# A change to a kernel

A Trainium2 kernel in raw Bass. Each change is traced through the code before it is run; then its result is given, and at the end why.

## The inputs

From the reference program:

~~~python
D_MODEL = 1024
BATCH = 1
SEQ = 2048
DEPTH = 1
MIX_WIDTH = D_MODEL
ATTN_WIDTH = MIX_WIDTH // 2
SSM_WIDTH = MIX_WIDTH - ATTN_WIDTH
N_ATTN_HEADS = 4
ATTN_HEAD_DIM = ATTN_WIDTH // (2 * N_ATTN_HEADS)
ATTN_VALUE_DIM = 2 * ATTN_HEAD_DIM
Q_BLOCK = 128
SSM_GROUP = 16
N_SSM_GROUPS = SSM_WIDTH // SSM_GROUP
SSM_STATE = 64
DT_MIN = 1e-3
DT_MAX = 1e-1
N_EXPERT_GROUPS = 4
EXPERTS_PER_GROUP = 8
N_EXPERTS = N_EXPERT_GROUPS * EXPERTS_PER_GROUP
TOP_K_INNER = 2
EXPERT_FF = 512
MOE_BLOCK = 128
IN_COLS = 3 * ATTN_WIDTH + SSM_WIDTH
RMS_EPS = 1e-6
kernel_name = "hymba_diffattn_s5_hiermoe_block"
~~~

The reference program's inputs, by name, type and shape:

~~~text
x: float32 [1, 2048, 1024]
norm_attn: float32 [1, 1024]
w_in: float32 [1, 1024, 2048]
lambda_q1: float32 [1, 64]
lambda_k1: float32 [1, 64]
lambda_q2: float32 [1, 64]
lambda_k2: float32 [1, 64]
attn_subln: float32 [1, 128]
ssm_lam_re: float32 [1, 32, 64]
ssm_lam_im: float32 [1, 32, 64]
ssm_log_dt: float32 [1, 32]
ssm_b_re: float32 [1, 32, 64, 16]
ssm_b_im: float32 [1, 32, 64, 16]
ssm_c_re: float32 [1, 32, 16, 64]
ssm_c_im: float32 [1, 32, 16, 64]
ssm_d: float32 [1, 32, 16]
w_glu: float32 [1, 512, 512]
b_glu: float32 [1, 512]
ssm_norm: float32 [1, 512]
w_out: float32 [1, 1024, 1024]
norm_moe: float32 [1, 1024]
w_router_group: float32 [1, 1024, 4]
b_router_group: float32 [1, 4]
w_router_expert: float32 [1, 1024, 32]
b_router_expert: float32 [1, 32]
w_gate: float32 [1, 32, 1024, 512]
w_up: float32 [1, 32, 1024, 512]
w_down: float32 [1, 32, 512, 1024]
norm_final: float32 [1024]
~~~

## The kernel

This version passes the check below. Parts that the changes do not touch are left out, as marked.

~~~python
from contextlib import ExitStack, contextmanager
import math
import numpy as np
import concourse.bass as bass
import concourse.mybir as mybir
F32 = mybir.dt.float32
I32 = mybir.dt.int32
F32R = mybir.dt.float32r
ALU = mybir.AluOpType
ACT = mybir.ActivationFunctionType
AX = mybir.AxisListType
P = 128
SEQ = 2048
D = 1024
KT = D // P
NT = SEQ // P
HEADS = 4
HD = 64
VD = 128
# ... lines 20 to 27 left out
BANK = 512
EPS = 1e-6
SLOPES = [2.0 ** (-8.0 * (h + 1) / HEADS) for h in range(HEADS)]
# ... lines 31 to 67 left out
        self.at = at = Placed(nc)
# ... lines 69 to 120 left out
def norm_project_prepare(nc, ident, r8, shared, a, d):
# ... lines 122 to 130 left out
    with ExitStack() as ctx:
        U = shared.U
        sb = Row(shared.at, 160, 206.5)
        at = lambda *args: shared.at(*args)[0]
        sem = ctx.enter_context(phase_semaphores(nc))
        bank = [ctx.enter_context(nc.psum_tensor(f"a_bank{i}", [P, BANK], F32)) for i in range(8)]
# ... lines 137 to 139 left out
        gain = uf[:, 5 * D:6 * D]
        raw_a = at("w_in_raw", [P, 4, SW], 144)
        raw = (raw_a[:], uf[:, 6 * D:8 * D].rearrange("p (k n) -> p k n", k=4))
        whi, wlo = at("w_in_hi", [P, 2, KT, SW], 32, F32R), at("w_in_lo", [P, 2, KT, SW], 64, F32R)
        ht = at("hT_parts", [P, RING, 2, BANK], 96, F32R)
        ev = at("proj_out", [P, 4, BANK], 152)
        qk_out = at("qk_out", [P, 8, BANK], 144)
# ... lines 147 to 198 left out
        batch_at_tile = {i + 1: b for b, i in enumerate(w_at_tile)}
        batch_at_unit = {w_at_unit(b) + 3: b for b in range(WITH_TILE, NHB)}
        with nc.Block() as block:
            @block.sync
            def _(sp):
# ... lines 204 to 212 left out
                sp.dma_start(gain, a["norm_attn"].to_broadcast([P, D])).then_inc(gain_in, 16)
# ... lines 214 to 272 left out
                for r, name in enumerate(("w1", "w2")):
                    sp.dma_start(shared.mats[:, 0, 0, r, first], d[name][0][:, first]).then_inc(shared.w_first, 16)
                sp.wait_ge(table_stored, 64)
                for r, name in enumerate(("cos", "sin")):
# ... lines 277 to 283 left out
                for r, name in enumerate(("q", "q2")):
                    sp.dma_start(shared.mats[:, 0, 1, r, first], d[name][0][:, first].rearrange("p g k c -> p g (k c)")).then_inc(shared.q_first, 16)
                for r, name in enumerate(("w1", "w2")):
                    sp.dma_start(shared.mats[:, 0, 0, r, later], d[name][0][:, later]).then_inc(shared.batch_in[0], 16)
                for r, name in enumerate(("cos", "sin")):
                    sp.dma_start(shared.tables[:, 0, r, later], d[name][0][:, later]).then_inc(shared.batch_in[0], 16)
                for r, name in enumerate(("q", "q2")):
# ... lines 291 to 293 left out
            def _(pool):
# ... lines 295 to 299 left out
                for v, halves in enumerate((("ssm_c_re", "ssm_c_im"), ("ssm_c_im", "ssm_c_re"))):
                    for half, name in enumerate(halves):
# ... lines 302 to 311 left out
                for b in range(NHB):
# ... lines 313 to 322 left out
                    if b == 2:
                        for n, name in enumerate(("lambda_q1", "lambda_k1", "lambda_q2", "lambda_k2")):
# ... lines 325 to 330 left out
            def _(act):
                act.preload_act_table(ACT.Sqrt)
                def square(i):
# ... lines 334 to 336 left out
                    act.activation(xn[:, i % 2], x[:, i % 3], ACT.Square, accum_out=ss[:, i:i + 1]).then_inc(sq_done, 1)
# ... lines 338 to 340 left out
                def w_hi(slot, half, loaded):
                    act.wait_ge(raw_in[half], 16 * loaded)
                    act.activation(whi[:, slot, 4 * half:4 * half + 4], raw[half], ACT.Copy).then_inc(whi_done, 1)
                def rows_hi(i):
                    for h in range(2):
# ... lines 346 to 349 left out
                        act.activation(ht[:, 2 * (i % 4) + h, 0], bank[h][:], ACT.Copy).then_inc(hT_hi, 1)
                def out(n):
# ... lines 352 to 354 left out
                    act.activation(ev[:, n % 4], bank[4 + n % 3][:], ACT.Copy).then_inc(ev_done, 1)
# ... lines 356 to 359 left out
                def parameters():
                    act.wait_ge(par_T, 1)
                    step = Step(act, par_T_used)
                    step(act.activation(sm[:, 1:3, :], bank[7][:, 0:2 * NG].rearrange("p (a g) -> p a g", a=2), ACT.Copy))
                    c1v, c2v = (bank[2 + i][:].rearrange("p (g c) -> p g c", g=NG) for i in range(2))
                    step(act.activation(C1[0:NS], c1v[0:NS], ACT.Copy))
                    step(act.activation(C1[NS:P], c1v[NS:P], ACT.Copy, scale=-1.0))
                    step(act.activation(C2[:], c2v, ACT.Copy, scale=-1.0))
# ... lines 368 to 370 left out
                def batch(b):
# ... lines 372 to 375 left out
                    act.activation(W1[:], v, ACT.Copy).then_inc(wT_used, 1)
                    act.activation(W2[:, :, 0:NS], v[:, :, NS:P], ACT.Copy).then_inc(wT_used, 1)
                    act.activation(W2[:, :, NS:P], v[:, :, 0:NS], ACT.Copy, scale=-1.0).then_inc(wT_used, 1)
                def hi_out(n):
# ... lines 380 to 385 left out
                    elif m < 4:
# ... lines 387 to 390 left out
                    act.activation(qk_out[:, hi_slot(n)].bitcast(F32R), bank[4 + n % 3][:], ACT.Copy,
                                   scale=HD ** -0.5 / SLOPES[h] if is_q(n) else 1.0).then_inc(ev_done, 1)
                def parts_store(n):
# ... lines 394 to 396 left out
                    for part, s in enumerate((hi_slot(n), lo_slot(n))):
# ... lines 398 to 439 left out
            def _(dve):
                step = Step(dve, prep)
                s = lambda k: sm[:, k, :]
                def norm(i):
                    dve.wait_ge(sq_done, i + 1)
                    dve.tensor_scalar(rstd[:, i:i + 1], ss[:, i:i + 1], 1.0 / D, EPS, ALU.mult, ALU.add).then_inc(rstd_step, 1)
                    dve.wait_ge(sqrt_done, i + 1)
                    dve.reciprocal(rstd[:, i:i + 1], rstd[:, i:i + 1]).then_inc(rstd_step, 1)
                    dve.wait_ge(rstd_step, 2 * i + 2)
                    if i == 0:
                        dve.wait_ge(gain_in, 16)
                    dve.scalar_tensor_tensor(xn[:, i % 2], x[:, i % 3], rstd[:, i:i + 1], gain,
                                             ALU.mult, ALU.mult).then_inc(xn_done, 1)
# ... lines 453 to 512 left out
                def turn(src, out, cos, sin, t):
                    step(dve.tensor_tensor(out, src, cos, ALU.mult))
                    step(dve.tensor_tensor(t, src, sin, ALU.mult))
                    step(dve.tensor_tensor(out[:, 0], out[:, 0], t[:, 1], ALU.subtract))
                    step(dve.tensor_tensor(out[:, 1], out[:, 1], t[:, 0], ALU.add))
                def powers():
                    k = 1
                    while k < CH:
                        by = [r[:, :, k].rearrange("p (o g q) -> p o g q", o=1, q=1).to_broadcast([P, 2, NG, k]) for r in (PR, PI)]
                        t = tmp[:, 0:2 * NG * k].rearrange("p (r g k) -> p r g k", r=2, g=NG)
                        turn(pw[:, :, :, 1:k + 1], pw[:, :, :, k + 1:2 * k + 1], by[0], by[1], t)
# ... lines 524 to 546 left out
                def level(table, e, gs, n):
# ... lines 548 to 550 left out
                    turn(table[:, :, :, 0:k], table[:, :, :, k:2 * k], by[0], by[1], t)
# ... lines 552 to 590 left out
                def prepare_at_tile(i):
                    if i == 1:
                        steps_of_time()
                    elif i == 2:
                        angles()
                    elif i == 3:
                        inputs()
                    elif i == 4:
                        inputs_scaled()
                    elif i == 5:
                        powers()
                    elif i == 6:
                        anchors(range(0, 4))
                    elif i == 7:
                        anchors(range(4, 8))
                    elif i == 8:
                        anchors(range(8, 10))
                        first_levels()
                    elif i == 9:
                        matrices_w(0)
                        matrices_q(0)
                    elif i == 10:
                        levels(0, range(3, 7))
                    elif i == 11:
                        levels_end(0)
                        matrices_w(1)
                    elif i == 12:
                        matrices_q(1)
                    elif i == 13:
                        levels(1, range(3, 7))
                    elif i == 14:
                        levels_end(1)
                def prepare_at_unit(n):
# ... lines 624 to 628 left out
                    elif part == 1:
                        matrices_q(b)
                    elif part == 2:
# ... lines 632 to 634 left out
                def lambda_at_unit(n):
# ... lines 636 to 640 left out
                    elif n == P1 + 29:
                        exact_exp(step, dve, ls[:, 1], ls[:, 0], ls[:, 2], ls[:, 3], smi[:, 0:2])
                    elif n == P1 + 30:
# ... lines 644 to 646 left out
                norm(0)
# ... lines 648 to 650 left out
                norm(1)
                for i in range(NT):
# ... lines 653 to 657 left out
                    if i + 2 < NT:
                        norm(i + 2)
# ... lines 660 to 677 left out
            def _(pe):
                def rows_T(i):
# ... lines 680 to 683 left out
                    for h in range(2):
                        for k in range(4):
                            last = pe.transpose(bank[h][:, k * P:(k + 1) * P], xn[:, i % 2, 4 * h + k:D:KT], ident[:])
                        last.then_inc(hT_psum, 1)
                def parameters():
                    pe.wait_ge(param_in, 16 * 8)
                    for r in range(2):
                        pe.transpose(bank[7][:, r * NG:(r + 1) * NG], lamin[:, r].rearrange("g h n -> g (h n)"),
                                     ident[0:NG, 0:NG])
                    for v in range(2):
                        for b in range(NB):
                            last = pe.transpose(bank[2 + v][:, b * P:(b + 1) * P], cin[:, v, b].rearrange("p h n -> p (h n)"), ident[:])
                    last.then_inc(par_T, 1)
                def batch(b):
# ... lines 698 to 702 left out
                    for g in range(HB):
                        last = pe.transpose(bank[2 + b % 2][:, g * P:(g + 1) * P],
                                            Wn[:, g].rearrange("p i c -> p (i c)"), ident[:])
# ... lines 706 to 762 left out
                for n in range(P1, UNITS):
# ... lines 764 to 768 left out
                    elif j == 6:
                        columns((n, n + 1))
def s5_groups(nc, ident, r8, shared, a, d):
    NP = NG // 2
    with ExitStack() as ctx:
        U, M, Tb = shared.U, shared.taps, shared.tables
        Wb, Qb = shared.mats[:, :, 0], shared.mats[:, :, 1]
        sb, sb_low = Row(shared.at, 128, 144), Row(shared.at, 96, 112)
        sem = ctx.enter_context(phase_semaphores(nc))
        bank = [ctx.enter_context(nc.psum_tensor(f"b_bank{i}", [P, BANK], F32)) for i in range(8)]
# ... lines 779 to 792 left out
        with nc.Block() as block:
            @block.sync
            def _(sp):
                for b in range(1, NB):
                    if b >= 2:
                        sp.wait_ge(y_done, 4 * (b - 1))
                    for r, name in enumerate(("w1", "w2")):
                        sp.dma_start(Wb[:, b % 2, r], d[name][b]).then_inc(batch_in[b % 2], 16)
                    for r, name in enumerate(("cos", "sin")):
                        sp.dma_start(Tb[:, b % 2, r], d[name][b]).then_inc(batch_in[b % 2], 16)
                    for r, name in enumerate(("q", "q2")):
# ... lines 804 to 848 left out
            def _(act):
# ... lines 850 to 855 left out
                def regroup(p):
                    if p >= 3:
                        act.wait_ge(uT, p - 2)
                    act.activation(Ut[:, p % 3].rearrange("m e t c -> m t e c"),
                                   U[:, :, :, 2 * p * GC:2 * (p + 1) * GC].rearrange("m h j (e c) -> m (h j) e c", e=2),
                                   ACT.Copy).then_inc(regrouped, 1)
                regroup(0)
                regroup(1)
                for p in range(NP):
                    if p + 2 < NP:
                        regroup(p + 2)
                    if p == 6:
                        act.wait_ge(w_glu_in, 16)
                        act.activation(shared.w_glu_hi[:], shared.w_glu[:], ACT.Copy).then_inc(w_hi_done, 1)
# ... lines 870 to 872 left out
                    act.activation(Ug[:, p % 3], bank[p % 2][:].rearrange("p (g m) -> p g m", g=2), ACT.Copy).then_inc(ug_ready, 1)
# ... lines 874 to 878 left out
            def _(pe):
                def u_T(p):
# ... lines 881 to 883 left out
                    for e in range(2):
                        for h in range(2):
                            last = pe.transpose(bank[p % 2][:, e * NCH + h * P:e * NCH + (h + 1) * P],
                                                Ut[:, p % 3, e, CH * h:CH * (h + 1)].rearrange("m j c -> m (j c)"), ident[:])
                    last.then_inc(uT, 1)
                def states(p):
# ... lines 890 to 892 left out
                    elif p == 2 or p % 4 == 0:
# ... lines 894 to 930 left out
def s5_gate(nc, ident, ones, shared, srs, a, d):
    HALF = CH
    with ExitStack() as ctx:
        Y, ramp = shared.U, shared.ramp
        at = lambda *args: shared.at(*args)[0]
        sb = Row(shared.at, 188, 206.5)
        sem = ctx.enter_context(phase_semaphores(nc))
        bank = [ctx.enter_context(nc.psum_tensor(f"g_bank{i}", [P, BANK], F32)) for i in range(8)]
        yT, yT_hi, yT_lo = at("yT", [P, 4, SEQ], 32), at("yT_hi", [P, 4, SEQ], 96, F32R), at("yT_lo", [P, 4, SEQ], 64, F32R)
# ... lines 940 to 945 left out
        ssmT = at("ssmT", [P, 2, 4, BANK], 128)
# ... lines 947 to 953 left out
        glu_done, sig_done, gated, squared, added, scaled, sum_done, sum_used = (
            sem(n) for n in ("glu_done", "sig_done", "gated", "squared", "added", "scaled", "sum_done", "sum_used"))
        part = lambda t, n: t[:].rearrange("p k (h m j) -> p k h m j", h=2, j=CH)[:, :, n // CH, :, n % CH]
        turned = lambda n: bank[n % 4][:].rearrange("p (k m) -> p k m", k=4)
        with nc.Block() as block:
            @block.sync
            def _(sp):
# ... lines 961 to 971 left out
                for t in range(4):
                    sp.wait_ge(scaled, 4 * (t + 1))
# ... lines 974 to 977 left out
            def _(pool):
# ... lines 979 to 981 left out
                pool.iota(ti, pattern=[[1, SEQ]], base=-(SEQ - P), channel_multiplier=-1).then_inc(ramp_step, 1)
# ... lines 983 to 985 left out
                pool.affine_select(out=t, in_=t, pattern=[[-1, SEQ]], compare_op=ALU.is_ge,
                                   fill=-BIG, base=SEQ - P, channel_multiplier=1).then_inc(ramp_step, 1)
                pool.wait_ge(ramp_step, 3)
            @block.scalar
            def _(act):
                def columns(n):
                    act.wait_ge(yT_psum, n + 1)
                    if by_act(n):
                        act.activation(part(yT, n), turned(n), ACT.Copy).then_inc(yT_act, 1)
                        act.activation(part(yT_hi, n), turned(n), ACT.Copy).then_inc(hi_done, 1)
                    else:
                        act.wait_ge(yT_dve, dve_before(n + 1))
                        act.activation(part(yT_hi, n), part(yT, n), ACT.Copy).then_inc(hi_done, 1)
# ... lines 999 to 1002 left out
                for n in range(16):
# ... lines 1004 to 1006 left out
                    act.activation(sg[:, n % 2], bank[4 + n % 3][:], ACT.Sigmoid, bias=bg[:, n % 4:n % 4 + 1]).then_inc(sig_done, 1)
# ... lines 1008 to 1011 left out
            def _(dve):
# ... lines 1013 to 1029 left out
                for n in range(16):
# ... lines 1031 to 1033 left out
                    if n >= 2:
                        dve.wait_ge(scaled, n - 1)
# ... lines 1036 to 1045 left out
                    dve.tensor_scalar(ssmT[:, t % 2, oc], z[:, n % 2], gg[:, oc:oc + 1], None, ALU.mult).then_inc(scaled, 1)
# ... lines 1047 to 1059 left out
            def _(pe):
                def columns(n):
# ... lines 1062 to 1066 left out
                    for k in range(4):
                        last = pe.transpose(bank[n % 4][:, k * P:(k + 1) * P], Y[:, n // CH, n % CH, k * P:(k + 1) * P], ident[:])
# ... lines 1069 to 1090 left out
                    if n < 4:
                        columns(HALF + 2 * n)
                        columns(HALF + 2 * n + 1)
                    if n % 4 == 1 and t:
                        sums(t - 1)
# ... lines 1096 to 1109 stand in the diff
        sem = ctx.enter_context(phase_semaphores(nc))
        bank = [ctx.enter_context(nc.psum_tensor(f"c_bank{i}", [P, BANK], F32)) for i in range(8)]
# ... lines 1112 to 1118 stand in the diff
        aT = at("map_T", [P, 2, BANK], 100)
        o = at("o_head", [P, 2, NT, VD], 184)
        oss = sb("o_sumsq", [P, 2, NT])
        neg_lam, gain = shared.lam[:, 0:1], shared.lam[:, 1:2]
        qk_in = [sem(f"qk_in{c}") for c in range(4)]
        v_in = [sem(f"v_in{i}") for i in range(2)]
        wo_in = sem("w_out_in")
        qk_done, scored, maxed, exped, inv_done, scale_step, mixed = (
# ... lines 1127 to 1132 stand in the diff
                top, low = slice(0, HD), slice(HD, P)
                def source(name, part, h, c):
                    return d[name][part, h].rearrange("(m p) t -> p m t", m=2)[:, :, c * BANK:(c + 1) * BANK]
                def load_q(h, c):
                    for rows, part in ((top, 0), (low, 1)):
# ... lines 1138 to 1142 left out
                def load_v(h):
                    sp.dma_start(v[h % 2][:], d["v"].rearrange("(t p) c -> p t c", p=P)[:, :, h * VD:(h + 1) * VD]
# ... lines 1145 to 1150 left out
                for h in range(1, HEADS):
                    for c in range(4):
                        sp.wait_ge(qk_done, 2 * pairs_before[NT * (h - 1) + GRP * (c + 1)])
# ... lines 1154 to 1156 left out
                        if c == 1:
                            if h >= 2:
                                sp.wait_ge(pv_chunk, pairs_before[NT * (h - 1)])
                            load_v(h)
                    for c in range(1, 4):
                        load_k(h, c)
                sp.wait_ge(wo_in, 16)
            @block.vector
# ... lines 1165 to 1172 stand in the diff
                        x0 = c * BANK + SEQ - P - P * i
# ... lines 1174 to 1180 stand in the diff
                    dve.tensor_reduce(nm[:, s], mx[:, s, :, 0:nch], AX.X, ALU.max, negate=True).then_inc(maxed, 1)
                def mix(u):
                    s, L = u % SLOTS, width(u)
                    dve.wait_ge(exped, 2 * (u + 1))
                    if u >= SLOTS:
                        dve.wait_ge(o_sq, u - SLOTS + 1)
                    dve.reciprocal(ri[:, s], rs[:, s]).then_inc(inv_done, 1)
# ... lines 1188 to 1198 stand in the diff
                    r = oss[:, h % 2].rearrange("p (t o) -> p t o", o=1).to_broadcast([P, NT, VD])
                    dve.tensor_tensor(o[:, h % 2], o[:, h % 2], r, ALU.mult).then_inc(fin_dve, 1)
                for n in range(UN + 1):
                    if n < UN:
                        score(n)
# ... lines 1204 to 1210 stand in the diff
                def exp(u, m):
# ... lines 1212 to 1218 stand in the diff
                    w = min(BANK, width(u) - c * BANK)
                    act.wait_ge(mapT, n + 1)
                    if n >= 2:
                        act.wait_ge(pv_chunk, n - 1)
                    act.activation(aT[:, n % 2, 0:w], bank[4 + n % 2][:, 0:w], ACT.Copy).then_inc(aT_ready, 1)
                def rows_out(u):
                    h, i = u // NT, u % NT
                    act.wait_ge(inv_done, u + 1)
# ... lines 1227 to 1262 stand in the diff
                    h, i = u // NT, u % NT
                    if c == 0 and i % GRP == 0:
                        if u == 0:
                            pe.wait_ge(shared.first_qk_in, 96)
                        else:
                            pe.wait_ge(qk_in[i // GRP], 96 * (h if i == 0 else h + 1))
                    n = pairs_before[u] + c
                    w = min(BANK, width(u) - c * BANK)
                    if n >= 2:
                        pe.wait_ge(scored, 2 * (n - 1))
                    for m in range(2):
                        qt, out = q_of(i // GRP)[:, m, i % GRP * P:(i % GRP + 1) * P].bitcast(F32R), bank[2 * (n % 2) + m][:, 0:w]
                        pe.matmul(out, qt, k_of(4 * h + c, 0)[:, m, 0:w].bitcast(F32R), start=True, stop=False)
                        pe.matmul(out, qt, k_of(4 * h + c, 1)[:, m, 0:w].bitcast(F32R), start=False, stop=True).then_inc(qk_done, 1)
# ... lines 1277 to 1289 stand in the diff
                    w = min(BANK, width(u) - c * BANK) // P
                    pe.wait_ge(aT_ready, n + 1)
                    if c == 0 and u % NT == 0:
                        pe.wait_ge(v_in[h % 2], 16 * (h // 2 + 1))
                    if c == 0 and u >= 2:
                        pe.wait_ge(o_used, u - 1)
# ... lines 1296 to 1330 stand in the diff
    with ExitStack() as ctx:
        hTl = under("h2T_lo")
        sb = lambda name, shape, dt=F32: ctx.enter_context(nc.sbuf_tensor(name, shape, dt))
        sem = ctx.enter_context(phase_semaphores(nc))
        bank = [ctx.enter_context(nc.psum_tensor(f"d_bank{i}", [P, BANK], F32)) for i in range(8)]
# ... lines 1336 to 1345 left out
        gain = sb("gain_moe", [P, D])
# ... lines 1347 to 1362 left out
        GR = 4
        of = lambda t: slice(t % GR * P, (t % GR + 1) * P)
# ... lines 1365 to 1367 left out
        with nc.Block() as block:
            @block.sync
            def _(sp):
# ... lines 1371 to 1379 left out
                sp.dma_start(gain[:], a["norm_moe"].to_broadcast([P, D])).then_inc(gain_in, 16)
# ... lines 1381 to 1404 left out
            def _(act):
                def mix_hi(i):
                    if i >= 2:
                        act.wait_ge(mm_done, 2 * (i - 1))
                    act.activation(mh[:, i % 2, 0:4], oT[:, :, i * P:(i + 1) * P], ACT.Copy).then_inc(mh_done, 1)
                    act.wait_ge(ssm_in[i % 2], 16 * (i // 2 + 1))
                    act.activation(mh[:, i % 2, 4:KT], ssm[:, i % 2], ACT.Copy).then_inc(mh_done, 1)
                act.activation(srs[:], srs[:], ACT.Sqrt).then_inc(ssm_root, 1)
                mix_hi(0)
                for n, (ks, cols) in enumerate(quarter):
# ... lines 1415 to 1417 left out
                    act.activation(woh[:, ks, cols], wo[n // 2][:, ks], ACT.Copy).then_inc(woh_done, 1)
                act.wait_ge(wr_in, 64)
                act.activation(wr2[:, :, 0:W], wr[:], ACT.Copy).then_inc(wr2_hi, 1)
                act.wait_ge(wol_done, 4)
                def h2_hi(t):
                    for h in range(2):
# ... lines 1424 to 1426 left out
                        act.activation(hTh[:, 4 * h:4 * h + 4, of(t)], bank[4 + h][:].rearrange("p (k t) -> p k t", k=4), ACT.Copy
                                       ).then_inc(hTh_done, 1)
                def logits_out(g):
# ... lines 1430 to 1433 left out
                    act.activation(logits_T[:, cols], bank[6][0:2 * W, cols], ACT.Copy).then_inc(lgT_out, 1)
                for i in range(NT):
# ... lines 1436 to 1438 left out
                    act.activation(junk[:], x1[:, i % 2], ACT.Square, accum_out=ss[:, i:i + 1]).then_inc(sq_done, 1)
# ... lines 1440 to 1449 left out
            def _(dve):
                def h2_lo(t):
                    for h in range(2):
                        dve.wait_ge(hTh_done, 2 * t + h + 1)
                        dve.tensor_tensor(hTl[:, 4 * h:4 * h + 4, of(t)], bank[4 + h][:].rearrange("p (k t) -> p k t", k=4),
                                          hTh[:, 4 * h:4 * h + 4, of(t)], ALU.subtract).then_inc(hTl_done, 1)
# ... lines 1456 to 1460 left out
                def mix_lo(i):
                    dve.wait_ge(mh_done, 2 * i + 1)
                    dve.tensor_tensor(ml[:, i % 2, 0:4], oT[:, :, i * P:(i + 1) * P], mh[:, i % 2, 0:4], ALU.subtract).then_inc(ml_done, 1)
# ... lines 1464 to 1466 left out
                for n, (ks, cols) in enumerate(quarter):
# ... lines 1468 to 1474 left out
                dve.tensor_tensor(two[:], ident[0:2 * W, 0:W], ident[0:2 * W, W:2 * W], ALU.add).then_inc(two_set, 1)
                dve.wait_ge(wr2_hi, 1)
                dve.tensor_tensor(wr2[:, :, W:2 * W], wr[:], wr2[:, :, 0:W], ALU.subtract).then_inc(wr2_lo, 1)
                for i in range(NT):
# ... lines 1479 to 1502 left out
                    dve.scalar_tensor_tensor(h2[:, i % 2], x1[:, i % 2], ss[:, i:i + 1], gain[:], ALU.mult, ALU.mult).then_inc(h2_done, 1)
# ... lines 1504 to 1516 left out
            def _(pe):
                def h2_T(t):
                    pe.wait_ge(h2_done, t + 1)
                    for h in range(2):
                        if t:
                            pe.wait_ge(hTl_done, 2 * t + h - 1)
                        for k in range(4):
                            last = pe.transpose(bank[4 + h][:, k * P:(k + 1) * P], h2[:, t % 2, 4 * h + k:D:KT], ident[:])
# ... lines 1525 to 1548 left out
                def last_router():
                    pe.wait_ge(hTh_done, 2 * NT)
                    for k in range(KT):
                        pe.matmul(bank[0][:, 0:2 * W], hTh[:, k, of(NT - 1)], wr2[:, k], start=k == 0, stop=False)
                    pe.wait_ge(hTl_done, 2 * NT)
                    for k in range(KT):
                        last = pe.matmul(bank[0][:, 0:2 * W], hTl[:, k, of(NT - 1)], wr2[:, k], start=False, stop=k == KT - 1)
# ... lines 1556 to 1582 left out
class RouteConstants:
# ... lines 1584 to 1586 left out
        self.earlier = sb("earlier", [P, P], F32R)
        self.pair, self.spare_pair = sb("pair_id", [P, 2, NT]), sb("spare_pair", [P, 1])
        self.step = sem("constant_step")
    def fill(self, pool, ones):
        ints = self.count[:].bitcast(I32)
        pool.iota(ints[:, 0:NT], pattern=[[P, NT]], base=0, channel_multiplier=1).then_inc(self.step, 1)
        pool.iota(ints[:, NT:NT + 1], pattern=[[1, 1]], base=SEQ, channel_multiplier=1).then_inc(self.step, 1)
# ... lines 1594 to 1607 left out
def route(nc, ident, ones, logits, const, ids, gate_ids, meta, store, a, d):
    W = NEG + NE
    with ExitStack() as ctx:
        sb = lambda name, shape, dt=F32: ctx.enter_context(nc.sbuf_tensor(name, shape, dt))
        sem = ctx.enter_context(phase_semaphores(nc))
        bank = [ctx.enter_context(nc.psum_tensor(f"r_bank{i}", [P, BANK], F32)) for i in range(4)]
# ... lines 1614 to 1643 left out
        with nc.Block() as block:
            @block.sync
            def _(sp):
# ... lines 1647 to 1650 left out
                sp.dma_start(d["gates"][0:2 * SEQ].rearrange("(t p k) o -> p t (k o)", p=P, k=2), gates[:]).then_inc(gates_st, 16)
                sp.wait_ge(gates_st, 16)
            @block.gpsimd
            def _(pool):
# ... lines 1655 to 1658 left out
                pool.dma_start(d["x1"][SEQ:SEQ + P], store.out[:]).then_inc(store.out_st, 16)
                pool.dma_start(d["h2"][SEQ:SEQ + P], store.out[:]).then_inc(spare_st, 16)
                pool.dma_start(d["gates"][2 * SEQ:].rearrange("(p k) o -> p (k o)", k=2), store.out[:, 0:2]).then_inc(spare_st, 16)
# ... lines 1662 to 1669 left out
            def _(act):
                def split_hi(w, i):
                    act.wait_ge(w_in[w][i], 16)
                    act.activation(whi[w][:, halves[i]], raw[w][:, halves[i]], ACT.Copy).then_inc(hi_done[w], 1)
                act.wait_ge(exp_in, 1)
                act.activation(gex[:], gex[:], ACT.Exp).then_inc(exp_done, 1)
                split_hi(0, 0)
                act.wait_ge(exp_in, 3)
                act.activation(eex[:], eex[:], ACT.Exp).then_inc(exp_done, 1)
                act.activation(p2[:], p2[:], ACT.Exp).then_inc(exp_done, 1)
# ... lines 1680 to 1684 left out
            def _(pe):
# ... lines 1686 to 1694 left out
                for f in range(2):
                    last = pe.matmul(bank[3][0:1, f * P:(f + 1) * P], per_row[:, f:f + 1], ident[:], start=True, stop=True)
# ... lines 1697 to 1705 left out
            def _(dve):
# ... lines 1707 to 1732 left out
                for k, oh in enumerate((oh1, oh2)):
# ... lines 1734 to 1791 left out
class ExpertStore:
    def __init__(self, nc, ctx, sem):
# ... lines 1794 to 1798 left out
        self.out, self.spare = sb("rows_out", [P, D]), sb("spare", [P, 4])
# ... lines 1800 to 1815 left out
def experts(nc, ident, ones, ids, gate_ids, meta, store, a, d):
    with ExitStack() as ctx:
        sb = lambda name, shape, dt=F32: ctx.enter_context(nc.sbuf_tensor(name, shape, dt))
        sem = ctx.enter_context(phase_semaphores(nc))
        bank = [ctx.enter_context(nc.psum_tensor(f"m_bank{i}", [P, BANK], F32)) for i in range(7)]
# ... lines 1821 to 1835 left out
        with nc.Block() as block:
# ... lines 1837 to 1895 left out
            def _(act):
                def split_hi(w, order, i):
                    act.wait_ge(w_in[w][i], 16 * order + 16)
                    act.activation(whi[w][:, halves[i]], raw[w][:, halves[i]], ACT.Copy).then_inc(hi_done[w], 1)
                def rows_hi(h, want):
                    act.wait_ge(xT_psum, want)
                    act.activation(xh[:, 4 * h:4 * h + 4], XT[h][:].rearrange("p (k t) -> p k t", k=4), ACT.Copy).then_inc(xh_done, 1)
                def hidden_hi(want):
                    act.wait_ge(hT_psum, want)
                    act.activation(hh[:], HT[:].rearrange("p (k t) -> p k t", k=FT), ACT.Copy).then_inc(hh_done, 1)
                def out_half(h, b):
# ... lines 1907 to 1910 left out
                    act.activation(out[:, h * BANK:(h + 1) * BANK], DN[h][:], ACT.Copy, scale=gate[:, 0:1]).then_inc(d_used, 1)
# ... lines 1912 to 1951 left out
                act.activation(last_copy[:], ones[:, 0:1], ACT.Copy)
# ... lines 1953 to 2004 left out
            def _(pe):
                def rows_T(h):
                    for k in range(4):
                        last = pe.transpose(XT[h][:, k * P:(k + 1) * P], x[:, 4 * h + k:D:KT], ident[:])
# ... lines 2009 to 2016 left out
                def hidden_T(b):
# ... lines 2018 to 2020 left out
                    for k in range(FT):
                        last = pe.transpose(HT[:, k * P:(k + 1) * P], hid[:, k:FF:FT], ident[:])
# ... lines 2023 to 2071 left out
def finish(nc, a, d, out):
    R = 6
    with ExitStack() as ctx:
# ... lines 2075 to 2078 left out
        gain = sb("gain_final", [P, D])
# ... lines 2080 to 2083 left out
        with nc.Block() as block:
            @block.sync
            def _(sp):
                for i in range(NT):
# ... lines 2088 to 2090 left out
                    if i == 1:
                        sp.dma_start(gain[:], a["norm_final"].rearrange("(o n) -> o n", o=1).to_broadcast([P, D])).then_inc(gain_in, 16)
            @block.scalar
            def _(act):
                def square(i):
# ... lines 2096 to 2098 left out
                    act.activation(junk[:], x[:, i % R], ACT.Square, accum_out=ss[:, i:i + 1]).then_inc(sq, 1)
# ... lines 2100 to 2110 left out
            def _(dve):
                for i in range(NT):
# ... lines 2113 to 2121 left out
                    dve.scalar_tensor_tensor(y[:, i % R], x[:, i % R], ss[:, i:i + 1], gain[:], ALU.mult, ALU.mult).then_inc(normed, 1)
def hybrid_layer(nc, a, out):
    dram = lambda name, shape, dt=F32: nc.dram_tensor(name, shape, dt, kind="Internal").ap()
    d = {
        "u": dram("u_d", [SEQ, SW]), "v": dram("v_d", [SEQ, SW]), "hT": dram("hT_d", [2, P, 2, 4, SEQ]),
        "qT": dram("qT_d", [2, HEADS, P, SEQ]), "kT": dram("kT_d", [2, HEADS, P, SEQ]),
# ... lines 2128 to 2130 left out
        "gates": dram("gates_d", [2 * (SEQ + P), 1]),
        "x1": dram("x1_d", [SEQ + P, D]), "h2": dram("h2_d", [SEQ + P, D]),
        "ssmT": dram("ssmT_d", [P, 4, SEQ]), "taps": dram("taps_d", [CH, GC, NG, GC]),
    }
    with ExitStack() as ctx:
        sem = ctx.enter_context(phase_semaphores(nc))
        ident = ctx.enter_context(nc.sbuf_tensor("ident", [P, P], F32))
        r8 = ctx.enter_context(nc.sbuf_tensor("r8", [P, NG], F32))
        ident_step = sem("ident_step")
        with nc.Block() as block:
            @block.gpsimd
            def _(pool):
                pool.memset(ident[:], 0.0).then_inc(ident_step, 1)
                pool.wait_ge(ident_step, 1)
                pool.affine_select(out=ident[:], in_=ident[:], pattern=[[-1, P]], compare_op=ALU.not_equal, fill=1.0,
# ... lines 2146 to 2156 left out
        norm_project_prepare(nc, ident, r8, shared, a, d)
        s5_groups(nc, ident, r8, shared, a, d)
        s5_gate(nc, ident, ones, shared, srs, a, d)
        logits = ctx.enter_context(nc.sbuf_tensor("logits", [P, NT, NEG + NE], F32))
        const = RouteConstants(nc, ctx, sem)
        with nc.sbuf_tensor("attn_T", [P, HEADS, SEQ], F32) as oT, nc.sbuf_tensor("w_out_first", [P, KT, BANK], F32) as wo:
            attention(nc, ident, ones, shared, oT, wo, a, d)
            out_projection(nc, ident, ones, oT, wo, srs, logits, const, a, d)
# ... lines 2165 to 2167 left out
        with ExitStack() as held, phase_semaphores(nc) as expert_sem:
            store = ExpertStore(nc, held, expert_sem)
            route(nc, ident, ones, logits, const, ids, gate_ids, meta, store, a, d)
            experts(nc, ident, ones, ids, gate_ids, meta, store, a, d)
        finish(nc, a, d, out)
# ... lines 2173 to 2195 left out
~~~

## The check

Each version is built for the chip and then run in the instruction-level simulator with its race detector on. The run must end, and the outputs must be finite and agree with the reference within bounds. A version can fail by a data race, a semaphore race, a deadlock, NaN or inf, wrong values, a read of memory that it has not written, or a refusal by the build. The simulator fills memory that was never written with NaN and refuses most reads of bytes that still belong to an earlier tile.

## Change 1, to the kernel above

~~~diff
--- before.py
+++ after.py
@@ -1096,14 +1096,17 @@
                 sums(3)
 def attention(nc, ident, ones, shared, oT, wo, a, d):
     UN = HEADS * NT
-    SLOTS = 3
+    SLOTS = 6
+    FIRST_HELD, SECOND_HELD = 4, 2
+    LATER = 3
     GRP = 4
     width = lambda u: (u % NT + 1) * P
     chunks_of = lambda u: (u % NT + 1 + GRP - 1) // GRP
     pairs_before = [0]
     for u in range(UN):
         pairs_before.append(pairs_before[-1] + chunks_of(u))
-    NORM_AT = [(h + 1) * NT + 4 for h in range(HEADS - 1)]
+    NORM_AT = [(h + 1) * NT + LATER + 2 for h in range(HEADS - 1)]
+    HEAD_T_AT = {n + 2 + t: (h, 2 * t) for h, n in enumerate(NORM_AT) for t in range(2)}
     with ExitStack() as ctx:
         at = lambda *args: shared.at(*args)[0]
         sb = Row(shared.at, 200, 206.5)
@@ -1112,7 +1115,8 @@
         q_of = lambda c: shared.q[:, c]
         k_of = lambda n, part: shared.k[:, KSLOTS - 1 - n % KSLOTS, part]
         ramp = shared.ramp
-        S = at("scores", [P, SLOTS, 2, SEQ], 52)
+        S = at("scores", [P, FIRST_HELD, SEQ], 52), at("scores_second", [P, SECOND_HELD, SEQ], 52 + 8 * FIRST_HELD)
+        of = lambda u, m, c0, c1: S[m][:, u % (SECOND_HELD if m else FIRST_HELD), c0:c1]
         v = at("v_head0", [P, NT, VD], 104), at("v_head1", [P, NT, VD], 176)
         mx, nm, rs = sb("max_part", [P, SLOTS, 2, 4]), sb("neg_max", [P, SLOTS, 2]), sb("row_sum", [P, SLOTS, 2])
         ri, c2 = sb("row_inv", [P, SLOTS, 2]), sb("map2_scale", [P, SLOTS, 1])
@@ -1127,6 +1131,7 @@
             sem(n) for n in ("qk_done", "scored", "maxed", "exped", "inv_done", "scale_step", "mixed"))
         mapT, aT_ready, pv_chunk, o_used, o_sq = (sem(n) for n in ("mapT", "aT_ready", "pv_chunk", "o_used", "o_sq"))
         fin_dve, fin_act, fin_T, fin_out = (sem(n) for n in ("fin_dve", "fin_act", "fin_T", "fin_out"))
+        out_of = lambda u: bank[6 + u % 2][:, 0:VD]
         with nc.Block() as block:
             @block.sync
             def _(sp):
@@ -1165,8 +1170,10 @@
             def _(dve):
                 def score(u):
                     h, i, s = u // NT, u % NT, u % SLOTS
-                    if u >= SLOTS:
-                        dve.wait_ge(mapT, pairs_before[u - SLOTS + 1])
+                    if u >= FIRST_HELD:
+                        dve.wait_ge(mapT, pairs_before[u - FIRST_HELD + 1])
+                    if u >= SECOND_HELD:
+                        dve.wait_ge(mixed, u - SECOND_HELD + 1)
                     L, nch = width(u), chunks_of(u)
                     for c in range(nch):
                         w = min(BANK, L - c * BANK)
@@ -1174,7 +1181,7 @@
                         n = pairs_before[u] + c
                         for m in range(2):
                             dve.wait_ge(qk_done, 2 * n + m + 1)
-                            dve.tensor_tensor_reduce(S[:, s, m, c * BANK:c * BANK + w], bank[2 * (n % 2) + m][:, 0:w],
+                            dve.tensor_tensor_reduce(of(u, m, c * BANK, c * BANK + w), bank[2 * (n % 2) + m][:, 0:w],
                                                      ramp[:, x0:x0 + w], SLOPES[h], -BIG, ALU.add, ALU.max,
                                                      mx[:, s, m, c:c + 1]).then_inc(scored, 1)
                     dve.wait_ge(scored, 2 * pairs_before[u + 1])
@@ -1188,11 +1195,15 @@
                     dve.wait_ge(inv_done, u + 1)
                     dve.scalar_tensor_tensor(c2[:, s], rs[:, s, 0:1], neg_lam, ri[:, s, 1:2], ALU.mult, ALU.mult).then_inc(scale_step, 1)
                     dve.wait_ge(scale_step, u + 1)
-                    dve.scalar_tensor_tensor(S[:, s, 0, 0:L], S[:, s, 1, 0:L], c2[:, s, 0:1], S[:, s, 0, 0:L],
+                    dve.scalar_tensor_tensor(of(u, 0, 0, L), of(u, 1, 0, L), c2[:, s, 0:1], of(u, 0, 0, L),
                                              ALU.mult, ALU.add).then_inc(mixed, 1)
                 def norm(h):
+                    mean(h)
+                    scaled(h)
+                def mean(h):
                     dve.wait_ge(o_sq, NT * (h + 1))
                     dve.tensor_scalar(oss[:, h % 2], oss[:, h % 2], 1.0 / VD, EPS, ALU.mult, ALU.add).then_inc(fin_dve, 1)
+                def scaled(h):
                     dve.wait_ge(fin_act, h + 1)
                     dve.reciprocal(oss[:, h % 2], oss[:, h % 2]).then_inc(fin_dve, 1)
                     dve.wait_ge(fin_dve, 3 * h + 2)
@@ -1204,7 +1215,9 @@
                     if n >= 1:
                         mix(n - 1)
                     if n in NORM_AT:
-                        norm(NORM_AT.index(n))
+                        mean(NORM_AT.index(n))
+                    if n - 1 in NORM_AT:
+                        scaled(NORM_AT.index(n - 1))
                 norm(HEADS - 1)
             @block.scalar
             def _(act):
@@ -1212,7 +1225,7 @@
                     s, L = u % SLOTS, width(u)
                     if m == 0:
                         act.wait_ge(maxed, u + 1)
-                    act.activation(S[:, s, m, 0:L], S[:, s, m, 0:L], ACT.Exp, bias=nm[:, s, m:m + 1],
+                    act.activation(of(u, m, 0, L), of(u, m, 0, L), ACT.Exp, bias=nm[:, s, m:m + 1],
                                    accum_out=rs[:, s, m:m + 1]).then_inc(exped, 1)
                 def evacuate(u, c):
                     n = pairs_before[u] + c
@@ -1227,36 +1240,38 @@
                     act.wait_ge(pv_chunk, pairs_before[u + 1])
                     if i == 0 and h >= 2:
                         act.wait_ge(fin_T, 4 * (h - 1))
-                    act.activation(o[:, h % 2, i], bank[6 + u % 2][:, 0:VD], ACT.Copy, scale=ri[:, u % SLOTS, 0:1]).then_inc(o_used, 1)
+                    act.activation(o[:, h % 2, i], out_of(u), ACT.Copy, scale=ri[:, u % SLOTS, 0:1]).then_inc(o_used, 1)
                     if u:
                         act.wait_ge(o_sq, u)
-                    act.activation(bank[6 + u % 2][:, 0:VD], bank[6 + u % 2][:, 0:VD], ACT.Square, scale=ri[:, u % SLOTS, 0:1], accum_out=oss[:, h % 2, i:i + 1]).then_inc(o_sq, 1)
+                    act.activation(out_of(u), out_of(u), ACT.Square, scale=ri[:, u % SLOTS, 0:1], accum_out=oss[:, h % 2, i:i + 1]).then_inc(o_sq, 1)
                 def root(h):
                     act.wait_ge(fin_dve, 3 * h + 1)
                     act.activation(oss[:, h % 2], oss[:, h % 2], ACT.Sqrt).then_inc(fin_act, 1)
-                def finish(h):
-                    for t in range(4):
-                        act.wait_ge(fin_T, 4 * h + t + 1)
-                        act.activation(oT[:, h, t * BANK:(t + 1) * BANK], bank[4 + t % 2][:], ACT.Copy,
-                                       scale=gain).then_inc(fin_out, 1)
-                for n in range(1, UN + 2):
-                    late = chunks_of(n - 2) if n >= 2 else 0
+                def finish(h, t, n):
+                    act.wait_ge(fin_T, 4 * h + t + 1)
+                    act.activation(oT[:, h, t * BANK:(t + 1) * BANK], bank[4 + n % 2][:], ACT.Copy,
+                                   scale=gain).then_inc(fin_out, 1)
+                for n in range(1, UN + LATER + 1):
+                    late = chunks_of(n - LATER) if LATER <= n < UN + LATER else 0
                     if n <= UN:
                         exp(n - 1, 0)
                     for c in range(min(late, 2)):
-                        evacuate(n - 2, c)
+                        evacuate(n - LATER, c)
                     if n <= UN:
                         exp(n - 1, 1)
                     for c in range(2, late):
-                        evacuate(n - 2, c)
-                    if n >= 2:
-                        rows_out(n - 2)
+                        evacuate(n - LATER, c)
+                    if n > LATER:
+                        rows_out(n - LATER - 1)
                     if n in NORM_AT:
                         root(NORM_AT.index(n))
-                    if n - 1 in NORM_AT:
-                        finish(NORM_AT.index(n - 1))
+                    if n in HEAD_T_AT:
+                        h, t = HEAD_T_AT[n]
+                        finish(h, t, pairs_before[n - LATER + 1])
+                        finish(h, t + 1, pairs_before[n - LATER + 1] + 1)
                 root(HEADS - 1)
-                finish(HEADS - 1)
+                for t in range(4):
+                    finish(HEADS - 1, t, pairs_before[UN] + t)
             @block.tensor
             def _(pe):
                 def qk(u, c):
@@ -1277,13 +1292,16 @@
                 def turn(u, c):
                     if c == 0:
                         pe.wait_ge(mixed, u + 1)
+                        if u + LATER - 1 in HEAD_T_AT:
+                            h, t = HEAD_T_AT[u + LATER - 1]
+                            pe.wait_ge(fin_out, 4 * h + t + 2)
                     n = pairs_before[u] + c
                     if n >= 2:
                         pe.wait_ge(aT_ready, n - 1)
                     w = min(BANK, width(u) - c * BANK) // P
                     for b in range(w):
                         last = pe.transpose(bank[4 + n % 2][:, b * P:(b + 1) * P],
-                                            S[:, u % SLOTS, 0, c * BANK + b * P:c * BANK + (b + 1) * P], ident[:])
+                                            of(u, 0, c * BANK + b * P, c * BANK + (b + 1) * P), ident[:])
                     last.then_inc(mapT, 1)
                 def pv(u, c):
                     h, n = u // NT, pairs_before[u] + c
@@ -1296,35 +1314,35 @@
                         pe.wait_ge(o_sq, u - 1)
                     for b in range(w):
                         kt = GRP * c + b
-                        last = pe.matmul(bank[6 + u % 2][:, 0:VD], aT[:, n % 2, b * P:(b + 1) * P], v[h % 2][:, kt],
+                        last = pe.matmul(out_of(u), aT[:, n % 2, b * P:(b + 1) * P], v[h % 2][:, kt],
                                          start=kt == 0, stop=kt == u % NT)
                     last.then_inc(pv_chunk, 1)
-                def head_T(h):
+                def head_T(h, t, n):
                     pe.wait_ge(fin_dve, 3 * (h + 1))
-                    for t in range(4):
-                        if t >= 2:
-                            pe.wait_ge(fin_out, 4 * h + t - 1)
-                        for b in range(4):
-                            last = pe.transpose(bank[4 + t % 2][:, b * P:(b + 1) * P], o[:, h % 2, 4 * t + b], ident[:])
-                        last.then_inc(fin_T, 1)
-                    pe.wait_ge(fin_out, 4 * h + 4)
-                for n in range(UN + 2):
+                    if h == HEADS - 1 and t >= 2:
+                        pe.wait_ge(fin_out, 4 * h + t - 1)
+                    else:
+                        pe.wait_ge(aT_ready, min(n - 1, pairs_before[UN]))
+                    for b in range(4):
+                        last = pe.transpose(bank[4 + n % 2][:, b * P:(b + 1) * P], o[:, h % 2, 4 * t + b], ident[:])
+                    last.then_inc(fin_T, 1)
+                for n in range(UN + LATER):
                     new = chunks_of(n) if n < UN else 0
-                    late = chunks_of(n - 2) if n >= 2 else 0
-                    for c in range(min(new, 1)):
-                        qk(n, c)
-                    for c in range(max(new - 1, late)):
-                        if c + 1 < new:
-                            qk(n, c + 1)
+                    late = chunks_of(n - LATER) if n >= LATER else 0
+                    for c in range(max(new, late + 1)):
                         if c < late:
-                            turn(n - 2, c)
-                            if c:
-                                pv(n - 2, c - 1)
-                    if late:
-                        pv(n - 2, late - 1)
-                    if n - 1 in NORM_AT:
-                        head_T(NORM_AT.index(n - 1))
-                head_T(HEADS - 1)
+                            turn(n - LATER, c)
+                        if c < new:
+                            qk(n, c)
+                        if 1 <= c <= late:
+                            pv(n - LATER, c - 1)
+                    if n in HEAD_T_AT:
+                        h, t = HEAD_T_AT[n]
+                        head_T(h, t, pairs_before[n - LATER + 1])
+                        head_T(h, t + 1, pairs_before[n - LATER + 1] + 1)
+                for t in range(4):
+                    head_T(HEADS - 1, t, pairs_before[UN] + t)
+                pe.wait_ge(fin_out, 4 * HEADS)
 def out_projection(nc, ident, ones, oT, wo_first, srs, logits, const, a, d):
     W = NEG + NE
     under = lambda name: nc.alloc_sbuf_tensor_at(name, [P, KT, BANK], F32R, offset=nc.sbuf_base - KT * BANK * 4)
~~~

### Trace

1. Hunks in order.
   - SLOTS goes 3→6. FIRST_HELD=4, SECOND_HELD=2 and LATER=3 are new. NORM_AT becomes 21, 37, 53. HEAD_T_AT becomes {23:(0,0), 24:(0,2), 39:(1,0), 40:(1,2), 55:(2,0), 56:(2,2)}.
   - S splits into a first map with 4 slots and a second map with 2, read through `of`. `out_of` names banks 6/7.
   - score waits on mapT and mixed. `norm` splits into mean and scaled, one DVE trip apart.
   - ACT evacuates unit n-3, runs rows_out for n-4, and finish takes one quarter at a time in bank 4+n%2.
   - PE turns unit n-3 before qk(n), and head_T runs in two halves.

2. Space. `at("scores", [P, FIRST_HELD, SEQ], 52)` is 4×8 KiB, so 52–84. The second is 2×8 KiB at 84–100. aT starts at 100 and `v_head0` at 104, so the old 48 KiB is covered exactly. The small row holds mx 192, nm 48, rs 48, ri 48, c2 24 and oss 128 bytes per partition, far below the 6.5 KiB row. Placed's body is left out; the two calls have the form of the other calls.

3. First-map slots: can score(u) overwrite a map still being transposed? Slot u%4 last held u-4. Its readers are exp, mix and turn(u-4). The wait `mapT, pairs_before[u - FIRST_HELD + 1]` covers turn's last chunk: u=4 needs mapT 1 (unit 0 has one pair), u=20 needs pb[17]. Turn itself waited on `mixed`, so exp and mix are covered by the same wait.

4. Second-map slots: slot u%2 last held u-2, read by exp(u-2,1) and mix(u-2). `dve.wait_ge(mixed, u - SECOND_HELD + 1)` is mixed ≥ u-1. DVE trip n runs score(n) then mix(n-1), so before score(2) mix(0) has already been issued at n=1. The wait can be met, and it covers both readers, since mix waited on exped 2(u-1).

5. Small slots at 6. ri[u%6] is written by mix(u) and read by rows_out(u-6). mix waits `o_sq, u - SLOTS + 1`, which is the square of u-6, the later reader. rows_out(u-6) runs in ACT trip u-2, before exp(u) in trip u+1 that mix(u) needs, so there is no cycle. rs, nm and mx are reused only after mixed u-1, well past their readers.

6. Loop bounds. PE runs n=0..66, turning n-3 from 0 to 63. ACT runs n=1..67: evacuation for 3≤n<67 gives units 0..63, and rows_out for n>3 gives 0..63. With late=4, `range(max(new, late+1))` reaches c=4, where pv(…,3) runs. With late=0, the pv guard `1 <= c <= late` never holds. All pairs are covered once and in order, so mapT, aT_ready and pv_chunk still count pairs.

7. Early trips. PE 0, 1, 2 only run qk. PE 3: turn(0,0) needs mixed 1, which is mix(0) at DVE trip 1, after score(1) and exp(0) in ACT trip 1. score(1) needs only qk(1). ACT 3 does exp(2,0), then evacuate(0,0), which needs mapT 1, then exp(2,1). ACT 4 runs rows_out(0), which needs pv_chunk 1 from PE 3. Everything moves.

8. A full trip: n=18, unit 15, late=4, new=1. turn 0; qk(18,0); turn 1, pv 0; turn 2, pv 1; turn 3, pv 2; pv 3.
   - turn 2 waits for evacuation of chunk 0. ACT does that right after exp(17,0), which needs score(17), hence qk(17) from PE 17.
   - ACT's evacuate chunk 2 waits pv_chunk for chunk 0, which PE issues before turn 2.
   - evacuate chunk 1 waits only for the last pv of unit 14.

   With new=4 (n=15, unit 12): qk(15,2) needs score(15,0), which needs mix(13), hence exp(13) in ACT 14. That ACT trip needs only PE 14 and older work. No cycle in either shape.

9. aT and banks 4/5 in the plain path. `pe.wait_ge(aT_ready, n - 1)` means pair n-2 has left the same bank. `act.wait_ge(pv_chunk, n - 1)` means pv has read aT of n-2. Banks 6/7: pv(u) waits `o_sq, u - 1`, so rows_out and the square of u-2 are complete. rows_out(u-2) runs in ACT u+2 and pv(u) in PE u+3. The PSUM page of the Trainium skill makes a clash a matter of bank and quadrant; the `aT_ready` and `o_sq` waits separate the engines on one bank.

10. Norm timing for h=0. At DVE 21, mean waits o_sq 16. Unit 15's rows_out is in ACT 19, ahead of exp(20) in ACT 21, which mix(20) needs. root is at ACT 21, waiting fin_dve 1. scaled is at DVE 22, waiting fin_act 1, after mix(21), which needs ACT 22. fin_dve still steps 1, 2, 3 per head, all by DVE. Head 1 units write `oss[:, 1]` and `o[:, 1]`, so the extra trip between mean and scaled does not meet them. Unit 32 would reuse half 0, but `act.wait_ge(fin_T, 4 * (h - 1))` demands fin_T 4, reached in PE 24, against ACT 36. The square that writes oss follows that wait.

11. head_T in the middle: which bank, and who still reads it? PE 23 turned unit 20, then head_T(0,0,pb[21]) and head_T(0,1,pb[21]+1). The waits are aT_ready ≥ pb[21]-1 and ≥ pb[21], meaning pairs pb[21]-2 and pb[21]-1 have left those very banks. ACT 23 evacuates unit 20 before reaching finish, so the waits are met. finish at ACT 23 uses `pairs_before[n - LATER + 1]`, also pb[21], so both engines name the same bank.

12. Then turn(21,0) in PE 24 would write bank 4+pb[21]%2. u+LATER-1=23 is in HEAD_T_AT, so it waits fin_out 0+0+2=2: both finish copies are complete. PE 24's head_T(0,2) uses pb[22], after unit 21's two pairs; it waits for pair pb[22]-2, and head_T(0,3) waits for pair pb[22]-1. turn(22,0) waits fin_out 4. The next head gives 4+0+2=6 and 8, matching the running counter.

13. Could these waits lock? ACT 23's finish needs fin_T from the end of PE 23. That end needs fin_dve 3 (DVE 22), evacuations of unit 20 (earlier in ACT 23), and qk(23) chunks, hence score(23) after mix(21), whose exp is in ACT 22. Nothing there needs work behind finish. PE 24 waits on ACT 23 only.

14. The tail. After PE 66, head_T(3,0) waits aT_ready pb[64]-1. t=1 waits min(pb[64], pb[64]), all evacuations. t=2 and t=3 wait fin_out 13 and 14, the finish of t-2 in the same bank. Twelve earlier finishes make that count right. ACT runs root(3) after trip 67 and DVE's norm(3) needs o_sq 64 from trip 67, so fin_dve 10, fin_act 4, fin_dve 12 follow. `pe.wait_ge(fin_out, 4 * HEADS)` is 16, which is reached.

15. Operands and loads. `of` gives [P, w] SBUF slices; in scalar_tensor_tensor both inputs start at partition 0, so the quadrant hazard on the VectorE page does not arise. load_v(h) still waits pv_chunk through head h-2; it reads only qk and pv counts, and the later pv merely delays it. pv(32) in PE 35 waits v_in, loaded after qk(23) and pv(15), both earlier. The SP lines left out are unchanged and cannot be checked.

16. Weighing: no unordered pair, unmet wait or unwritten read appears. The riskiest new access is head_T writing banks 4/5 between turned units; it is closed by its aT_ready wait in front and by `pe.wait_ge(fin_out, 4 * h + t + 2)` behind. The forecast is that the version should pass, with residual risk in the unseen placement code.

Verdict before the run: it passes the check (chance of passing: 90 in 100).

### Result

The version passed the check. It also gave the right result on a Trainium2 chip.

## Why change 1 passed

A near version failed with a data race:

~~~text
PsumBankConflict: PSUM bank conflict (core 0): PE WRITE(c_bank6) and the earlier Activation WRITE(c_bank6) both use PSUM bank 6, partitions 0-31, and nothing orders them: the earlier instruction is Activation instruction #376 and engine PE is only synchronized with Activation instructions through #373.
Prior Instruction I-7347 : ACT Activation out=[dt.float32@c_bank6_set:[[512, 128], [1, 128]], dt.float32@o_sumsq_5854_set:[[32, 128], [1, 1]]] in=[dt.float32@c_bank6_set:[[512, 128], [1, 128]], 0, dt.float32@row_inv_5850_set:[[12, 128], [1, 1]], 0] func=ActivationFunctionType.Square  update:S[o_sq]++1
[cut]
~~~

From that version to this one (the hunks that bear on the fault; 6 others are left out):

~~~diff
--- before.py
+++ after.py
@@ -1132,6 +1132,5 @@
         mapT, aT_ready, pv_chunk, o_used, o_sq = (sem(n) for n in ("mapT", "aT_ready", "pv_chunk", "o_used", "o_sq"))
         fin_dve, fin_act, fin_T, fin_out = (sem(n) for n in ("fin_dve", "fin_act", "fin_T", "fin_out"))
-        fin_bank = lambda h, t: bank[7] if h < HEADS - 1 else bank[4 + t % 2]
-        out_of = lambda u: bank[6][:, u % 2 * VD:(u % 2 + 1) * VD]
+        out_of = lambda u: bank[6 + u % 2][:, 0:VD]
         with nc.Block() as block:
             @block.sync
~~~

The closest risk is the output bank of `pv`. For that bank `pv(u)` waits `o_used` and `o_sq` only to u-1, so the squares of units 0 to u-2 are complete while the square of u-1 may still be running. That is enough because `out_of = lambda u: bank[6 + u % 2][:, 0:VD]` puts u and u-1 in different banks, and the previous user of u's bank is u-2. The kernel before the change wrote the same `bank[6 + u % 2]` in place.

The near version had `bank[6][:, u % 2 * VD:(u % 2 + 1) * VD]`, which gives two column ranges of one bank, because its `fin_bank` took bank 7. The same wait then left `pv(u)` unordered with the square of u-1. The message names a PE write and an Activation write, shown as `Square`, in `c_bank6`, with PE synchronized through #373 and the Activation at #376. The pair is likely `pv` of one unit and the square of the unit before, since the message prints no unit.

The rule comes from the message and the PSUM page of the Trainium skill: accesses by two engines to one bank and quadrant need an order, disjoint columns included. The near version's behaviour on the chip: not run.

The trace in hindsight. The forecast was right. Step 9 decided it, pairing the `o_sq` wait with banks 6/7; steps 11 and 12 close banks 4/5.

False details, none affecting the verdict:
- Step 8, "evacuate chunk 1 waits only for the last pv of unit 14": it also waits `mapT, n + 1`.
- Step 13, "qk(23) chunks, hence score(23)": `qk(23,1)` waits `scored` 2·pb[23], so unit 22's scores suffice.
- Step 13, "PE 24 waits on ACT 23 only": `pv(21)` also needs the unit 21 evacuations in ACT 24, and `turn(21,0)` needs `mixed` 22.

No cycle follows from the true waits. Steps 2 and 15 rested on left-out placement and SP lines; the pass settles those doubts for the check.

To carry over. When a change moves an accumulator between PSUM banks or packs two into one, recheck that the existing wait covers the last other-engine access to the whole bank and quadrant, not just to the same columns.
